# A change to a kernel

A Trainium2 kernel in Tile. Each change is traced through the code before it is run; then its result is given, and at the end why.

## The inputs

From the reference program:

~~~python
D_MODEL = 1024
BATCH = 1
SEQ = 512
DEPTH = 2
GRID_W = 64
D_MIX = D_MODEL
N_ATT_HEADS = 8
HEAD_DIM = 64
D_ATT = N_ATT_HEADS * HEAD_DIM
D_LRU = D_MIX - D_ATT
N_LRU_BLOCKS = 8
LRU_BLOCK = D_LRU // N_LRU_BLOCKS
WIN_H_MAX = 8
WIN_W = 16
CONV_LRU = 4
LRU_PAD = (2, 1)
LRU_C = 8.0
D_FF = 3 * D_MODEL
CONV_FFN = 3
D_IN = 3 * D_ATT + 2 * D_LRU
EPS = 1e-6
kernel_name = "hymba_natten_rglru_convffn_encoder"
_drawn_inputs = setup_inputs
def setup_inputs(seed: int = 0) -> dict:
    key = jax.random.key(seed)
    ks = jax.random.split(key, 20)
    f32 = jnp.float32
    nrm = lambda k, shape, s: jax.random.normal(k, shape, f32) * s
    a_c = jax.random.uniform(ks[8], (DEPTH, 2, D_LRU), f32, 0.9, 0.999)
    a0 = a_c ** (1.0 / LRU_C)
    lru_lam = jnp.log(a0) - jnp.log1p(-a0)
    return {
        "x": nrm(ks[0], (BATCH, SEQ, D_MODEL), 1.0),
        "g_mix": 1.0 + nrm(ks[1], (DEPTH, D_MODEL), 0.02),
        "w_in": nrm(ks[2], (DEPTH, D_MODEL, D_IN), D_MODEL ** -0.5),
        "rel_bias": nrm(ks[3], (DEPTH, N_ATT_HEADS, 2 * WIN_H_MAX - 1, 2 * WIN_W - 1), 0.5),
        "conv_lru_w": nrm(ks[4], (DEPTH, CONV_LRU, D_LRU), CONV_LRU ** -0.5),
        "conv_lru_b": nrm(ks[5], (DEPTH, D_LRU), 0.01),
        "lru_w": nrm(ks[6], (DEPTH, 2, 2, N_LRU_BLOCKS, LRU_BLOCK, LRU_BLOCK), LRU_BLOCK ** -0.5),
        "lru_b": nrm(ks[7], (DEPTH, 2, 2, D_LRU), 0.1),
        "lru_lam": lru_lam,
        "g_att": 1.0 + nrm(ks[9], (DEPTH, D_ATT), 0.02),
        "g_rec": 1.0 + nrm(ks[10], (DEPTH, D_LRU), 0.02),
        "w_out": nrm(ks[11], (DEPTH, D_MIX, D_MODEL), (2.0 * D_MIX) ** -0.5),
        "g_ffn": 1.0 + nrm(ks[12], (DEPTH, D_MODEL), 0.02),
        "w_up": nrm(ks[13], (DEPTH, D_MODEL, 2 * D_FF), D_MODEL ** -0.5),
        "conv_ffn_w": nrm(ks[14], (DEPTH, CONV_FFN, D_FF), CONV_FFN ** -0.5),
        "conv_ffn_b": nrm(ks[15], (DEPTH, D_FF), 0.01),
        "w_down": nrm(ks[16], (DEPTH, D_FF, D_MODEL), (2.0 * D_FF) ** -0.5),
        "g_final": 1.0 + nrm(ks[17], (D_MODEL,), 0.02),
    }
def setup_inputs(seed=0):
    import zlib
    import numpy as np
    out = dict(_drawn_inputs(seed))
    spreads = {}
    factors = {'g_att': 4.346, 'g_rec': 4.649, 'g_ffn': 4.16, 'conv_ffn_b': 8.0, 'g_final': 2.866}
    for name, (base, spread) in spreads.items():
        noise = np.random.default_rng([zlib.crc32(name.encode()), seed]).standard_normal(out[name].shape)
        drawn = base * np.exp(spread * noise) if base else spread * noise
        out[name] = __import__('jax').numpy.asarray(drawn.astype(out[name].dtype))
    for name, factor in factors.items():
        out[name] = (out[name] * factor).astype(out[name].dtype)
    return out
~~~

## The kernel

This version passes the check below.

~~~python
import math
from contextlib import ExitStack
import concourse.bass as bass
import concourse.tile as tile
from concourse import mybir
from concourse.masks import make_identity
from concourse._compat import with_exitstack
F32 = mybir.dt.float32
F32R = mybir.dt.float32r
AF = mybir.ActivationFunctionType
ALU = mybir.AluOpType
P = 128
D = 1024
T = 512
L = 2
H = 8
GW = 64
ROWS = T // GW
ND = D // P
DFF = 3 * D
NJ = DFF // P
DA = 512
NA = DA // P
EPS = 1e-6
MASKED = -1e30
HALF = NJ // 2
BLOCKS = [(0, 24, 0), (8, 32, 192), (24, 32, 192), (40, 24, 448)]
NBIAS = 640
def weight_plan():
    plan = []
    for l in range(L):
        def pairs(w, k0, nk, ms):
            for k in range(k0, k0 + nk, 2):
                plan.append((w, l, [(k + a, m) for a in range(2) for m in ms]))
        def column(w, m):
            plan.append((w, l, [(k, m) for k in range(8)]))
        pairs("w_in", 0, 8, [12, 13, 14, 15])
        for i in range(4):
            column("w_in", i)
            column("w_in", 4 + i)
            if i < 2:
                plan.append(("gate", l, [(2 * i + a, dg) for a in range(2) for dg in range(4)]))
        for i in range(8, 12):
            column("w_in", i)
        for i in range(16, 20):
            column("w_in", i)
        pairs("w_out", 0, 8, [0, 1, 2, 3])
        for m in range(4, 8):
            column("w_out", m)
        for hf in range(2):
            j0 = hf * HALF
            for j in range(j0, j0 + HALF):
                if j == 0:
                    pairs("w_up", 0, 8, [0, NJ, 1, NJ + 1])
                elif j > 1:
                    column("w_up", j)
                    column("w_up", NJ + j)
            pairs("w_down", j0, HALF, [0, 1, 2, 3])
            seq = [(j0 + k, m) for m in range(4, 8) for k in range(HALF)]
            for i in range(0, len(seq), 8):
                plan.append(("w_down", l, seq[i:i + 8]))
    return plan
COLS = {}
NCOLS = 0
for _l in range(L):
    for _n, _k in (("g_mix", 8), ("g_att", 4), ("g_rec", 4), ("g_ffn", 8), ("conv_lru_w", 16),
                   ("conv_lru_b", 4), ("conv_ffn_w", 72), ("conv_ffn_b", 24)):
        COLS[_n, _l] = NCOLS
        NCOLS += _k
for _n, _k in (("lru_b", 32), ("lru_lam", 16), ("g_final", 8)):
    COLS[_n] = NCOLS
    NCOLS += _k
@with_exitstack
def encoder(ctx: ExitStack, tc: tile.TileContext, x_d, w_d, cols_d, bias_d, out_d):
    nc = tc.nc
    plan = weight_plan()
    def pool(name, bufs, space=None):
        kw = {"space": space} if space is not None else {}
        return ctx.enter_context(tc.tile_pool(name=name, bufs=bufs, **kw))
    const = pool("const", 1)
    p_x = pool("p_x", 1)
    p_xg = pool("p_xg", 16)
    p_h = pool("p_h", 24)
    p_fb = pool("p_fb", 4)
    p_w4 = pool("p_w4", 1)
    p_t = pool("p_t", 12)
    p_r = pool("p_r", 3)
    p_s = pool("p_s", 8)
    p_raw = pool("p_raw", 4)
    p_hi = pool("p_hi", 4)
    p_lo = pool("p_lo", 4)
    p_b = pool("p_b", 2)
    PS = bass.MemoryType.PSUM
    ps_mm = pool("ps_mm", 3, PS)
    ps_s = pool("ps_s", 2, PS)
    ps_pt = pool("ps_pt", 2, PS)
    ps_o = pool("ps_o", 1, PS)
    def big(pl, tag, name, dt=F32):
        return pl.tile([P, T], dt, tag=tag, name=name)
    def psum(pl, name):
        return pl.tile([P, T], F32, tag="ps", name=name)
    def group_banks(which, name):
        if which == 0:
            return [psum(pl, f"{name}{i}") for i, pl in enumerate((ps_s, ps_s, ps_pt, ps_pt))]
        return [psum(pl, f"{name}{i}") for i, pl in enumerate((ps_mm, ps_mm, ps_mm, ps_o))]
    def f32(ap):
        return ap.bitcast(F32)
    def urgent(i=1):
        return tc.high_priority(offset=150) if i else ExitStack()
    raws, halves = {}, {}
    state = {"load": 0, "split": 0, "use": 0}
    AHEAD_LOAD, AHEAD_SPLIT = 6, 3
    def load_to(n):
        while state["load"] < min(n, len(plan)):
            i = state["load"]
            raws[i] = p_raw.tile([P, 1024], F32, tag="raw", name=f"raw{i}")
            nc.sync.dma_start(raws[i], w_d[i])
            state["load"] += 1
    def split_to(n):
        while state["split"] < min(n, len(plan)):
            i = state["split"]
            load_to(i + 1)
            raw = raws.pop(i)
            hi = p_hi.tile([P, 1024], F32R, tag="hi", name=f"hi{i}")
            lo = p_lo.tile([P, 1024], F32R, tag="lo", name=f"lo{i}")
            with urgent(i):
                nc.scalar.activation(hi, raw, AF.Copy)
                nc.vector.tensor_tensor(out=lo, in0=raw, in1=f32(hi), op=ALU.subtract)
            halves[i] = (hi, lo)
            state["split"] += 1
    def chunk(w, l, first):
        i = state["use"]
        assert plan[i][0] == w and plan[i][1] == l and plan[i][2][0] == first, (plan[i], w, l, first)
        split_to(i + 1 + AHEAD_SPLIT)
        load_to(i + 1 + AHEAD_LOAD)
        state["use"] += 1
        return halves.pop(i)
    def blk(c, i):
        return c[0][:, i * P:(i + 1) * P], c[1][:, i * P:(i + 1) * P]
    def mm3(ps, a, b, start, stop):
        nc.tensor.matmul(ps, a[0], b[0], start=start, stop=False)
        nc.tensor.matmul(ps, a[0], b[1], start=False, stop=False)
        nc.tensor.matmul(ps, a[1], b[0], start=False, stop=stop)
    def gemm_group(banks, w, l, k0, nk, ms, rhs, before_last=None):
        for k in range(0, nk, 2):
            if k == nk - 2 and before_last:
                before_last()
            rs = [rhs(k + a) for a in range(2)]
            c = chunk(w, l, (k0 + k, ms[0]))
            for a in range(2):
                for i in range(4):
                    mm3(banks[i], blk(c, 4 * a + i), rs[a], k + a == 0, k + a == nk - 1)
    def gemm_column(ps, w, l, m, rhs):
        c = chunk(w, l, (0, m))
        for k in range(8):
            mm3(ps, blk(c, k), rhs[k], k == 0, k == 7)
    cols = const.tile([P, NCOLS], F32, name="cols")
    x = []
    for k in range(ND):
        x.append(p_x.tile([P, T], F32, tag=f"x{k}", name=f"x{k}"))
    nc.scalar.dma_start(cols, cols_d)
    for k in range(ND):
        nc.sync.dma_start(x[k], x_d[k])
        if k % 2 == 0:
            load_to(k // 2 + 1)
    def col(name, i, l=None):
        o = COLS[name if l is None else (name, l)] + i
        return cols[:, o:o + 1]
    ones = const.tile([P, P], F32, name="ones")
    nc.gpsimd.memset(ones, 1.0)
    eps = const.tile([P, 1], F32, name="eps")
    nc.gpsimd.memset(eps, EPS)
    expo = const.tile([P, 4], F32, name="expo")
    nc.gpsimd.memset(expo, -0.5)
    ident = const.tile([P, P], F32, name="ident")
    make_identity(nc, ident)
    NL = 16
    lam = cols[:, COLS["lru_lam"]:COLS["lru_lam"] + NL]
    sp = const.tile([P, NL], F32, name="sp")
    spn = const.tile([P, NL], F32, name="spn")
    half_b = const.tile([P, 32], F32, name="half_b")
    def prepare_decay():
        e = const.tile([P, NL], F32, name="sp_e")
        s = const.tile([P, NL], F32, name="sp_s")
        s2 = const.tile([P, NL], F32, name="sp_s2")
        q = const.tile([P, NL], F32, name="sp_q")
        y = const.tile([P, NL], F32, name="sp_y")
        nc.vector.tensor_scalar(out=y, in0=lam, scalar1=-1.0, scalar2=None, op0=ALU.mult)
        nc.vector.tensor_tensor(out=s, in0=y, in1=lam, op=ALU.max)
        nc.scalar.activation(e, s, AF.Exp, scale=-1.0)
        nc.vector.tensor_scalar(out=s2, in0=e, scalar1=2.0, scalar2=None, op0=ALU.add)
        nc.vector.reciprocal(q, s2)
        nc.vector.tensor_tensor(out=s, in0=e, in1=q, op=ALU.mult)
        nc.vector.tensor_tensor(out=s2, in0=s, in1=s, op=ALU.mult)
        nc.vector.tensor_scalar(out=q, in0=s2, scalar1=1.0 / 17, scalar2=1.0 / 15, op0=ALU.mult, op1=ALU.add)
        for n in (13, 11, 9, 7, 5, 3, 1):
            nc.vector.tensor_tensor(out=q, in0=q, in1=s2, op=ALU.mult)
            nc.vector.tensor_scalar(out=q, in0=q, scalar1=1.0 / n, scalar2=None, op0=ALU.add)
        nc.vector.scalar_tensor_tensor(out=s, in0=s, scalar=2.0, in1=q, op0=ALU.mult, op1=ALU.mult)
        nc.vector.scalar_tensor_tensor(out=s, in0=y, scalar=0.0, in1=s, op0=ALU.max, op1=ALU.add)
        nc.vector.tensor_scalar(out=sp, in0=s, scalar1=4.0, scalar2=None, op0=ALU.mult)
        nc.vector.tensor_scalar(out=spn, in0=s, scalar1=-4.0, scalar2=None, op0=ALU.mult)
        nc.vector.tensor_scalar(out=half_b, in0=cols[:, COLS["lru_b"]:COLS["lru_b"] + 32],
                                scalar1=0.5, scalar2=None, op0=ALU.mult)
    def scaled_split(pl, tag, src, g, name):
        hi = big(pl, tag, name + "h", F32R)
        lo = big(pl, tag, name + "l", F32R)
        nc.scalar.activation(hi, src, AF.Copy, scale=g)
        nc.vector.scalar_tensor_tensor(out=lo, in0=src, scalar=g, in1=f32(hi), op0=ALU.mult, op1=ALU.subtract)
        return hi, lo
    def plain_split(pl, tag, src, name):
        hi = big(pl, tag, name + "h", F32R)
        lo = big(pl, tag, name + "l", F32R)
        nc.scalar.activation(hi, src, AF.Copy)
        nc.vector.tensor_tensor(out=lo, in0=src, in1=f32(hi), op=ALU.subtract)
        return hi, lo
    class Stats:
        def __init__(self, name):
            self.name = name
            self.acc = None
        def add(self, src):
            if self.acc is None:
                self.acc = big(p_r, "acc", self.name + "_acc")
                nc.scalar.activation(self.acc, src, AF.Square)
            else:
                sq = big(p_t, "t", self.name + "_sq")
                nc.scalar.activation(sq, src, AF.Square)
                nc.vector.tensor_tensor(out=self.acc, in0=self.acc, in1=sq, op=ALU.add)
        def columns(self, n):
            ps = psum(ps_mm, self.name + "_cps")
            for s in range(4):
                nc.tensor.matmul(ps[:, s:s + 1], self.acc[:, s * P:(s + 1) * P], ones[:, 0:1], start=True, stop=True)
            self.ms = p_s.tile([P, 4], F32, tag="ms", name=self.name + "_ms")
            nc.vector.tensor_scalar(out=self.ms, in0=ps[:, 0:4], scalar1=1.0 / n, scalar2=EPS,
                                    op0=ALU.mult, op1=ALU.add)
            self.r = p_s.tile([P, 4], F32, tag="rr", name=self.name + "_r")
            nc.gpsimd.tensor_tensor(out=self.r, in0=self.ms, in1=expo, op=ALU.pow)
            return self.r
        def rows(self, c):
            dg = big(p_t, "t", self.name + "_dg")
            for s in range(4):
                nc.vector.tensor_scalar(out=dg[:, s * P:(s + 1) * P], in0=ident, scalar1=c[:, s:s + 1], scalar2=None,
                                        op0=ALU.mult)
            ps = psum(ps_mm, self.name + "_rps")
            nc.tensor.matmul(ps, ones, dg, start=True, stop=True)
            r = big(p_r, "rb", self.name + "_rb")
            nc.scalar.activation(r, ps, AF.Copy)
            return r
        def rb(self, n):
            return self.rows(self.columns(n))
    def by_column(ap):
        return ap.rearrange("p (c r) -> p r c", r=ROWS)
    def by_row(ap):
        return ap.rearrange("p (r c) -> p r c", r=ROWS)
    class Scaled:
        def __init__(self, which, l):
            self.which, self.l = which, l
            self.st = Stats(f"{which}{l}")
            self.parts = {}
        def split(self, k):
            if k not in self.parts:
                self.parts[k] = scaled_split(p_xg, "xg", x[k], col(self.which, k, self.l),
                                             f"xg_{self.which}{self.l}_{k}")
            return self.parts[k]
        def ready(self, k):
            self.split(k)
            self.st.add(x[k])
    def layer(l, xn):
        xr_ps = group_banks(0, f"xr{l}_")
        rb = None
        def mix_norm():
            nonlocal rb
            if l == 0:
                for k in range(ND):
                    xn.ready(k)
            rb = xn.st.rb(D)
        gemm_group(xr_ps, "w_in", l, 0, 8, [12, 13, 14, 15], xn.split, mix_norm)
        xg = [xn.split(k) for k in range(ND)]
        if l == 0:
            prepare_decay()
        xc, xcs = [], []
        for t in range(4):
            xr = big(p_t, "t", f"xrs{l}_{t}")
            nc.vector.tensor_tensor(out=xr, in0=xr_ps[t], in1=rb, op=ALU.mult)
            c = big(p_h, "h", f"xc{l}_{t}")
            w = [col("conv_lru_w", 4 * k + t, l) for k in range(4)]
            nc.vector.tensor_scalar(out=c, in0=xr, scalar1=w[2], scalar2=col("conv_lru_b", t, l),
                                    op0=ALU.mult, op1=ALU.add)
            for dst, src, k in (((2, T), (0, T - 2), 0), ((1, T), (0, T - 1), 1), ((0, T - 1), (1, T), 3)):
                nc.vector.scalar_tensor_tensor(out=c[:, dst[0]:dst[1]], in0=xr[:, src[0]:src[1]], scalar=w[k],
                                               in1=c[:, dst[0]:dst[1]], op0=ALU.mult, op1=ALU.add)
            xc.append(c)
            xcs.append(plain_split(p_h, "h", c, f"xcs{l}_{t}"))
        fb = [None] * 4
        def lru_gates(t0, c):
            work = []
            four = p_w4.tile([P, 4 * T], F32, tag="w4", name=f"w4{l}{t0}")
            for t in (t0, t0 + 1):
                for d in range(2):
                    th_g = []
                    for g in range(2):
                        ps = psum(ps_mm, f"gp{l}{t}{d}{g}")
                        mm3(ps, blk(c, 4 * (t - t0) + 2 * d + g), xcs[t], True, True)
                        o = big(p_t, "t", f"gt{l}{t}{d}{g}") if g else four[:, len(work) * T:(len(work) + 1) * T]
                        i = ((l * 2 + d) * 2 + g) * 4 + t
                        nc.scalar.activation(o, ps, AF.Tanh, scale=0.5, bias=half_b[:, i:i + 1])
                        th_g.append(o)
                    tr, ti = th_g
                    i = (l * 2 + d) * 4 + t
                    a = big(p_t, "t", f"a{l}{t}{d}")
                    nc.scalar.activation(a, tr, AF.Exp, scale=spn[:, i:i + 1], bias=spn[:, i:i + 1])
                    nc.scalar.activation(tr, tr, AF.Tanh, scale=sp[:, i:i + 1], bias=sp[:, i:i + 1])
                    a2 = big(p_t, "t", f"a2{l}{t}{d}")
                    nc.scalar.activation(a2, a, AF.Square)
                    nc.vector.scalar_tensor_tensor(out=tr, in0=a2, scalar=1.0, in1=tr, op0=ALU.add, op1=ALU.mult)
                    nc.vector.scalar_tensor_tensor(out=ti, in0=ti, scalar=1.0, in1=xc[t], op0=ALU.add, op1=ALU.mult)
                    work.append((t, d, a, tr, ti))
            nc.scalar.activation(four, four, AF.Sqrt, scale=0.25)
            for t, d, a, w, ti in work:
                nc.vector.tensor_tensor(out=ti, in0=ti, in1=w, op=ALU.mult)
                if d == 0:
                    fb[t] = big(p_fb, "fb", f"fb{l}{t}")
                    nc.vector.tensor_tensor_scan(out=fb[t], data0=a, data1=ti, initial=0.0,
                                                 op0=ALU.mult, op1=ALU.add)
                else:
                    nc.vector.tensor_tensor_scan(out=w[:, ::-1], data0=a[:, ::-1], data1=ti[:, ::-1], initial=0.0,
                                                 op0=ALU.mult, op1=ALU.add)
                    nc.vector.tensor_tensor(out=fb[t], in0=fb[t], in1=w, op=ALU.add)
        q, k_ = [], []
        for i in range(4):
            for m, dst, nm in ((i, q, "q"), (4 + i, k_, "k")):
                ps = psum(ps_s if m < 4 else ps_pt, f"{nm}ps{l}{i}")
                gemm_column(ps, "w_in", l, m, xg)
                o = big(p_h, "h", f"{nm}{l}{i}")
                with urgent():
                    nc.vector.scalar_tensor_tensor(out=by_column(o), in0=by_row(ps), scalar=0.125 if m < 4 else 1.0,
                                                   in1=by_row(rb), op0=ALU.mult, op1=ALU.mult)
                dst.append(o)
            if i < 2:
                c = chunk("gate", l, (2 * i, 0))
                lru_gates(2 * i, c)
        vt = []
        for i in range(4):
            ps = psum(ps_s if i % 2 else ps_pt, f"vps{l}{i}")
            gemm_column(ps, "w_in", l, 8 + i, xg)
            o = big(p_h, "h", f"vt{l}{i}")
            with urgent():
                for src, dst, n in ((0, 8, 56), (56, 0, 8)):
                    nc.vector.tensor_tensor(out=by_column(o)[:, :, dst:dst + n], in0=by_row(ps)[:, :, src:src + n],
                                            in1=by_row(rb)[:, :, src:src + n], op=ALU.mult)
            vt.append(o)
        v, ve = [], []
        for s in range(4):
            ps = psum(ps_s if s % 2 else ps_pt, f"vtp{l}{s}")
            for i in range(4):
                nc.tensor.transpose(ps[:, i * P:(i + 1) * P], vt[i][:, s * P:(s + 1) * P], ident)
            if s:
                o = big(p_h, "h", f"v{l}{s}")
                nc.scalar.activation(o, ps, AF.Copy)
                v.append(o)
            else:
                for g in (1, 0):
                    o = big(p_h, "h", f"ve{l}{g}")
                    nc.vector.tensor_copy(o[0:64], ps[64 * g:64 * g + 64])
                    ve.append(o)
        rec_stats = Stats(f"rec{l}")
        att_stats = Stats(f"att{l}")
        recs = [None] * 4
        atts = [None] * 4
        def gate_tile(t):
            ps = psum(ps_mm, f"gate{l}{t}")
            gemm_column(ps, "w_in", l, 16 + t, xg)
            z = big(p_t, "t", f"z{l}{t}")
            nc.vector.tensor_tensor(out=z, in0=ps, in1=rb, op=ALU.mult)
            s = big(p_t, "t", f"zs{l}{t}")
            nc.scalar.activation(s, z, AF.Square)
            nc.vector.tensor_scalar(out=s, in0=s, scalar1=0.044715, scalar2=1.0, op0=ALU.mult, op1=ALU.add)
            nc.vector.tensor_tensor(out=s, in0=s, in1=z, op=ALU.mult)
            nc.scalar.activation(s, s, AF.Tanh, scale=math.sqrt(2.0 / math.pi))
            nc.vector.scalar_tensor_tensor(out=z, in0=s, scalar=1.0, in1=z, op0=ALU.add, op1=ALU.mult)
            nc.vector.scalar_tensor_tensor(out=fb[t], in0=fb[t], scalar=0.5, in1=z, op0=ALU.mult, op1=ALU.mult)
            rec_stats.add(fb[t])
        def finish_rec():
            f = p_s.tile([P, 4], F32, tag="f", name=f"f{l}")
            nc.vector.tensor_tensor(out=f, in0=att_stats.ms, in1=att_stats.r, op=ALU.mult)
            nc.vector.tensor_tensor(out=f, in0=f, in1=rec_stats.r, op=ALU.mult)
            rr = rec_stats.rows(f)
            for t in range(4):
                nc.vector.scalar_tensor_tensor(out=fb[t], in0=fb[t], scalar=col("g_rec", t, l), in1=rr,
                                               op0=ALU.mult, op1=ALU.mult)
                recs[t] = plain_split(p_xg, "xg", fb[t], f"rec{l}{t}")
        o_ps = [None]
        def scores(h):
            p0 = 64 * (h % 2)
            bt = p_b.tile([P, NBIAS], F32, tag="bias", name=f"bias{l}{h}")
            nc.sync.dma_start(bt, bias_d[l, h])
            qt = q[h // 2][p0:p0 + 64, :]
            kt = k_[h // 2][p0:p0 + 64, :]
            pr = [None] * 4
            mx = p_s.tile([P, 4], F32, tag="mx", name=f"mx{l}{h}")
            sm = p_s.tile([P, 4], F32, tag="sm", name=f"sm{l}{h}")
            for pair in ((1, 2), (0, 3)):
                ps = psum(ps_s, f"s{l}{h}{pair[0]}")
                st_ = big(p_t, "t", f"p{l}{h}{pair[0]}")
                for n, b in enumerate(pair):
                    kc0, w, bo = BLOCKS[b]
                    nk = ROWS * w
                    reg = ps[:, n * 256:n * 256 + nk]
                    nc.tensor.matmul(reg, qt[:, b * P:(b + 1) * P], kt[:, ROWS * kc0:ROWS * (kc0 + w)],
                                     start=True, stop=True)
                    s = st_[:, n * 256:n * 256 + nk]
                    nc.vector.tensor_tensor_reduce(out=s, in0=reg, in1=bt[:, bo:bo + nk], scale=1.0, scalar=-3e38,
                                                   op0=ALU.add, op1=ALU.max, accum_out=mx[:, b:b + 1])
                    pr[b] = s
            nc.vector.tensor_scalar(out=mx, in0=mx, scalar1=-1.0, scalar2=None, op0=ALU.mult)
            for b in (1, 2, 0, 3):
                nc.scalar.activation(pr[b], pr[b], AF.Exp, bias=mx[:, b:b + 1], accum_out=sm[:, b:b + 1])
            nc.vector.reciprocal(sm, sm)
            for b in (1, 2, 0, 3):
                nc.vector.tensor_scalar(out=pr[b], in0=pr[b], scalar1=sm[:, b:b + 1], scalar2=None, op0=ALU.mult)
            return pr
        def values(h, pr):
            p0 = 64 * (h % 2)
            ch = slice(64 * h, 64 * h + 64)
            pt1 = psum(ps_pt, f"pt1{l}{h}")
            for n, (b, c0) in enumerate(((1, 0), (1, 16), (2, 0), (2, 16))):
                nc.tensor.transpose(pt1[:, n * P:(n + 1) * P], pr[b][:, 8 * c0:8 * c0 + P], ident)
            t1 = big(p_t, "t", f"pt1s{l}{h}")
            nc.scalar.activation(t1, pt1, AF.Copy)
            pt2 = psum(ps_pt, f"pt2{l}{h}")
            for n, (b, c0, w) in enumerate(((0, 8, 16), (3, 0, 16), (0, 0, 8), (3, 16, 8))):
                nc.tensor.transpose(pt2[:8 * w, n * P:(n + 1) * P], pr[b][:, 8 * c0:8 * (c0 + w)], ident)
            t2 = big(p_t, "t", f"pt2s{l}{h}")
            nc.vector.tensor_copy(t2[:, 0:256], pt2[:, 0:256])
            nc.scalar.activation(t2[0:64, 256:512], pt2[0:64, 256:512], AF.Copy)
            if h % 2 == 0:
                o_ps[0] = psum(ps_o, f"o{l}{h}")
            o = o_ps[0]
            def pv(b, terms):
                for n, (vt, pt) in enumerate(terms):
                    nc.tensor.matmul(o[p0:p0 + 64, b * P:(b + 1) * P], vt, pt, start=n == 0, stop=n == 1)
            pv(1, ((v[0][:, ch], t1[:, 0:P]), (v[1][:, ch], t1[:, P:2 * P])))
            pv(2, ((v[1][:, ch], t1[:, 2 * P:3 * P]), (v[2][:, ch], t1[:, 3 * P:4 * P])))
            pv(0, ((v[0][:, ch], t2[:, 0:P]), (ve[0][0:64, ch], t2[0:64, 2 * P:3 * P])))
            pv(3, ((v[2][:, ch], t2[:, P:2 * P]), (ve[1][0:64, ch], t2[0:64, 3 * P:4 * P])))
            if h % 2:
                i = h // 2
                hi = big(p_h, "h", f"atth{l}{i}", F32R)
                lo = big(p_h, "h", f"attl{l}{i}", F32R)
                g = col("g_att", i, l)
                at = big(p_t, "t", f"att{l}{i}")
                nc.vector.tensor_copy(by_row(at), by_column(o))
                nc.scalar.activation(hi, at, AF.Copy, scale=g)
                nc.vector.scalar_tensor_tensor(out=lo, in0=at, scalar=g, in1=f32(hi), op0=ALU.mult, op1=ALU.subtract)
                atts[i] = (hi, lo)
                att_stats.add(at)
        pr = {0: scores(0)}
        gate_tile(0)
        pr[1] = scores(1)
        for h in range(H):
            if h + 2 < H:
                pr[h + 2] = scores(h + 2)
            values(h, pr.pop(h))
            if h < 3:
                gate_tile(h + 1)
            if h == 4:
                rec_stats.columns(DA)
        ra = None
        def att_norm():
            nonlocal ra
            att_stats.columns(DA)
            finish_rec()
            ra = att_stats.rows(att_stats.r)
        def add_scaled(m, ps, r, nm):
            u = big(p_t, "t", nm)
            nc.vector.tensor_tensor(out=u, in0=ps, in1=r, op=ALU.mult)
            nc.vector.tensor_tensor(out=x[m], in0=x[m], in1=u, op=ALU.add)
        banks = group_banks(0, f"oa{l}")
        for k in range(0, 8, 2):
            if k == 2:
                att_norm()
            rs = atts if k < 4 else recs
            c = chunk("w_out", l, (k, 0))
            for a in range(2):
                for i in range(4):
                    mm3(banks[i], blk(c, 4 * a + i), rs[(k + a) % 4], k + a == 0, k + a == 7)
        xn2 = Scaled("g_ffn", l)
        for m in range(4):
            add_scaled(m, banks[m], ra, f"oas{l}{m}")
            xn2.ready(m)
        for m in range(4, 8):
            ps = psum(ps_mm, f"ob{l}{m}")
            gemm_column(ps, "w_out", l, m, atts + recs)
            add_scaled(m, ps, ra, f"oas{l}{m}")
            xn2.ready(m)
        rbf = [None]
        hs = {}
        def mlp_tile(j, pa, pl_):
            ua = big(p_t, "t", f"ua{l}{j}")
            nc.vector.tensor_tensor(out=ua, in0=pa, in1=rbf[0], op=ALU.mult)
            c = big(p_t, "t", f"uc{l}{j}")
            w = [col("conv_ffn_w", NJ * k + j, l) for k in range(3)]
            nc.vector.tensor_scalar(out=c, in0=ua, scalar1=w[1], scalar2=None, op0=ALU.mult)
            nc.vector.scalar_tensor_tensor(out=c[:, 1:], in0=ua[:, :T - 1], scalar=w[0], in1=c[:, 1:],
                                           op0=ALU.mult, op1=ALU.add)
            nc.vector.scalar_tensor_tensor(out=c[:, :T - 1], in0=ua[:, 1:], scalar=w[2], in1=c[:, :T - 1],
                                           op0=ALU.mult, op1=ALU.add)
            nc.scalar.activation(c, c, AF.Gelu_apprx_tanh, bias=col("conv_ffn_b", j, l))
            nc.vector.tensor_tensor(out=c, in0=pl_, in1=c, op=ALU.mult)
            hs[j] = plain_split(p_h, "h", c, f"h{l}_{j}")
        def ffn_norm():
            rbf[0] = xn2.st.rb(D)
        xn_next = Scaled("g_mix", l + 1)
        for hf in range(2):
            j0 = hf * HALF
            for j in range(j0, j0 + HALF):
                if j == 0:
                    banks = group_banks(0, f"up{l}")
                    gemm_group(banks, "w_up", l, 0, 8, [0, NJ, 1, NJ + 1], xn2.split, ffn_norm)
                    xg2 = [xn2.split(k) for k in range(ND)]
                    mlp_tile(0, banks[0], banks[1])
                    mlp_tile(1, banks[2], banks[3])
                elif j > 1:
                    pa = psum(ps_mm, f"pa{l}{j}")
                    gemm_column(pa, "w_up", l, j, xg2)
                    pl_ = psum(ps_s if j % 2 else ps_pt, f"pl{l}{j}")
                    gemm_column(pl_, "w_up", l, NJ + j, xg2)
                    mlp_tile(j, pa, pl_)
            def summed(m, ps):
                add_scaled(m, ps, rbf[0], f"dns{l}{hf}{m}")
                if hf == 1:
                    if l + 1 < L:
                        xn_next.ready(m)
                    else:
                        xn_next.st.add(x[m])
            banks = group_banks(0, f"dn{l}{hf}")
            gemm_group(banks, "w_down", l, j0, HALF, [0, 1, 2, 3], lambda k: hs[j0 + k])
            for m in range(4):
                summed(m, banks[m])
            n = 0
            for m in range(4, 8):
                ps = psum(ps_mm, f"dn{l}{hf}{m}")
                for k in range(HALF):
                    if n % 8 == 0:
                        c = chunk("w_down", l, (j0 + k, m))
                    mm3(ps, blk(c, n % 8), hs[j0 + k], k == 0, k == HALF - 1)
                    n += 1
                summed(m, ps)
        return xn_next
    xn = Scaled("g_mix", 0)
    for l in range(L):
        xn = layer(l, xn)
    rf = xn.st.rb(D)
    for k in range(ND):
        o = big(p_t, "t", f"out{k}")
        nc.vector.scalar_tensor_tensor(out=o, in0=x[k], scalar=col("g_final", k), in1=rf, op0=ALU.mult, op1=ALU.mult)
        (nc.sync if k % 2 else nc.scalar).dma_start(out_d[k], o)
def lay_out(inputs):
    import numpy as np
    a = {k: np.asarray(v) for k, v in inputs.items()}
    x_t = np.ascontiguousarray(a["x"][0].T).reshape(ND, P, T)
    blocks = {}
    for n in ("w_in", "w_out", "w_up", "w_down"):
        w = a[n]
        blocks[n] = w.reshape(L, w.shape[1] // P, P, w.shape[2] // P, P).transpose(0, 1, 3, 2, 4)
    gate = np.zeros((L, 4, 4, P, P), np.float32)
    for s in range(2):
        for d in range(2):
            for g in range(2):
                gate[:, :, 2 * d + g, 64 * s:64 * s + 64, 64 * s:64 * s + 64] = a["lru_w"][:, d, g, s::2]
    blocks["gate"] = gate
    plan = weight_plan()
    w_s = np.empty((len(plan), P, 8, P), np.float32)
    for i, (n, l, bs) in enumerate(plan):
        for b, (k, m) in enumerate(bs):
            w_s[i, :, b] = blocks[n][l, k, m]
    w_s = w_s.reshape(len(plan), P, 8 * P)
    cols = np.zeros((P, NCOLS), np.float32)
    def put(o, v):
        v = v.reshape(-1, P)
        cols[:, o:o + v.shape[0]] = v.T
    for l in range(L):
        for n in ("g_mix", "g_att", "g_rec", "g_ffn", "conv_lru_w", "conv_lru_b", "conv_ffn_w", "conv_ffn_b"):
            put(COLS[n, l], a[n][l])
    for n in ("lru_b", "lru_lam", "g_final"):
        put(COLS[n], a[n])
    rel = a["rel_bias"]
    bias = np.full((L, H, 16, ROWS, NBIAS), MASKED, np.float32)
    for q0, (kc0, w, bo) in ((0, BLOCKS[0]), (16, BLOCKS[1]), (48, BLOCKS[3])):
        part = bias[..., bo:bo + ROWS * w].reshape(L, H, 16, ROWS, w, ROWS)
        for qr in range(ROWS):
            for c in range(16):
                qc = q0 + c
                s = min(max(qc - 8, 0), GW - 16)
                win = rel[:, :, 7 - qr:15 - qr, s - qc + 15:s - qc + 31]
                part[:, :, c, qr, s - kc0:s - kc0 + 16, :] = win.transpose(0, 1, 3, 2)
        bias[..., bo:bo + ROWS * w] = part.reshape(L, H, 16, ROWS, ROWS * w)
    bias = bias.reshape(L, H, P, NBIAS)
    return {"in_x": x_t, "in_w": w_s, "in_cols": cols, "in_bias": bias}
def kernel(**inputs):
    import numpy as np
    import concourse.bacc as bacc
    from concourse.bass_utils import run_bass_kernel_spmd
    nc = bacc.Bacc("TRN2", target_bir_lowering=False, num_devices=1)
    arrays = lay_out(inputs)
    args = [nc.dram_tensor(n, v.shape, mybir.dt.from_np(v.dtype), kind="ExternalInput").ap()
            for n, v in arrays.items()]
    args.append(nc.dram_tensor("out_y", (ND, P, T), F32, kind="ExternalOutput").ap())
    with tile.TileContext(nc) as tc:
        encoder(tc, *args)
    r = run_bass_kernel_spmd(nc, [arrays], core_ids=[0])
    y = r.results[0]["out_y"].reshape(D, T)
    return np.ascontiguousarray(y.T).reshape(1, T, D)
~~~

## The check

Each version is built for the chip and then run in the instruction-level simulator with its race detector on. The run must end, and the outputs must be finite and agree with the reference within bounds. A version can fail by a data race, a semaphore race, a deadlock, NaN or inf, wrong values, a read of memory that it has not written, or a refusal by the build. The simulator fills memory that was never written with NaN and refuses most reads of bytes that still belong to an earlier tile. Tile gives a tile its slot at its first write; tiles of one tag take their slots in the order in which the code first writes them, while other ready work may be reordered; a deadlock over slots is found when the kernel is built. The race detector takes semaphore waits and drains, with what follows from them, as order. Queue order serves between TensorE's matmuls and transposes, except in the row-tile case below; on another engine it does not order a compute instruction's write after an earlier compute instruction's read, whatever the distance. It also counts as data races, when nothing orders them, two engines on one PSUM bank and 32-partition quadrant, reads included; two matmuls from different row tiles of one tiling mode into one bank and quadrant; and two Pool instructions in which different Q7 cores both read or both write the same 16 partitions, the cores being counted from each operand's start partition. A wait on an engine's compute instruction covers its earlier compute instructions. Most reads of SBUF or PSUM bytes last written under another tensor's name are refused, padding included.

## Change 1, to the kernel above

~~~diff
--- before.py
+++ after.py
@@ -26,6 +26,7 @@
 HALF = NJ // 2
 BLOCKS = [(0, 24, 0), (8, 32, 192), (24, 32, 192), (40, 24, 448)]
 NBIAS = 640
+MIX_ORDER = (8, 16, 9, 17, 18, 10, 19, 11)
 def weight_plan():
     plan = []
     for l in range(L):
@@ -40,9 +41,7 @@
             column("w_in", 4 + i)
             if i < 2:
                 plan.append(("gate", l, [(2 * i + a, dg) for a in range(2) for dg in range(4)]))
-        for i in range(8, 12):
-            column("w_in", i)
-        for i in range(16, 20):
+        for i in MIX_ORDER:
             column("w_in", i)
         pairs("w_out", 0, 8, [0, 1, 2, 3])
         for m in range(4, 8):
@@ -217,7 +216,7 @@
     class Stats:
         def __init__(self, name):
             self.name = name
-            self.acc = None
+            self.acc = self.ms = self.r = None
         def add(self, src):
             if self.acc is None:
                 self.acc = big(p_r, "acc", self.name + "_acc")
@@ -339,30 +338,20 @@
             if i < 2:
                 c = chunk("gate", l, (2 * i, 0))
                 lru_gates(2 * i, c)
-        vt = []
-        for i in range(4):
-            ps = psum(ps_s if i % 2 else ps_pt, f"vps{l}{i}")
+        v = [None] * 4
+        def value_tile(i):
+            ps = psum(ps_mm, f"vps{l}{i}")
             gemm_column(ps, "w_in", l, 8 + i, xg)
             o = big(p_h, "h", f"vt{l}{i}")
             with urgent():
                 for src, dst, n in ((0, 8, 56), (56, 0, 8)):
                     nc.vector.tensor_tensor(out=by_column(o)[:, :, dst:dst + n], in0=by_row(ps)[:, :, src:src + n],
                                             in1=by_row(rb)[:, :, src:src + n], op=ALU.mult)
-            vt.append(o)
-        v, ve = [], []
-        for s in range(4):
-            ps = psum(ps_s if s % 2 else ps_pt, f"vtp{l}{s}")
-            for i in range(4):
-                nc.tensor.transpose(ps[:, i * P:(i + 1) * P], vt[i][:, s * P:(s + 1) * P], ident)
-            if s:
-                o = big(p_h, "h", f"v{l}{s}")
-                nc.scalar.activation(o, ps, AF.Copy)
-                v.append(o)
-            else:
-                for g in (1, 0):
-                    o = big(p_h, "h", f"ve{l}{g}")
-                    nc.vector.tensor_copy(o[0:64], ps[64 * g:64 * g + 64])
-                    ve.append(o)
+            tp = psum(ps_mm, f"vtp{l}{i}")
+            for s in range(4):
+                nc.tensor.transpose(tp[:, s * P:(s + 1) * P], o[:, s * P:(s + 1) * P], ident)
+            v[i] = big(p_h, "h", f"v{l}{i}")
+            nc.scalar.activation(v[i], tp, AF.Copy)
         rec_stats = Stats(f"rec{l}")
         att_stats = Stats(f"att{l}")
         recs = [None] * 4
@@ -408,6 +397,10 @@
                     reg = ps[:, n * 256:n * 256 + nk]
                     nc.tensor.matmul(reg, qt[:, b * P:(b + 1) * P], kt[:, ROWS * kc0:ROWS * (kc0 + w)],
                                      start=True, stop=True)
+                for n, b in enumerate(pair):
+                    kc0, w, bo = BLOCKS[b]
+                    nk = ROWS * w
+                    reg = ps[:, n * 256:n * 256 + nk]
                     s = st_[:, n * 256:n * 256 + nk]
                     nc.vector.tensor_tensor_reduce(out=s, in0=reg, in1=bt[:, bo:bo + nk], scale=1.0, scalar=-3e38,
                                                    op0=ALU.add, op1=ALU.max, accum_out=mx[:, b:b + 1])
@@ -421,7 +414,7 @@
             return pr
         def values(h, pr):
             p0 = 64 * (h % 2)
-            ch = slice(64 * h, 64 * h + 64)
+            vh = [v[h // 2][:, s * P + p0:s * P + p0 + 64] for s in range(4)]
             pt1 = psum(ps_pt, f"pt1{l}{h}")
             for n, (b, c0) in enumerate(((1, 0), (1, 16), (2, 0), (2, 16))):
                 nc.tensor.transpose(pt1[:, n * P:(n + 1) * P], pr[b][:, 8 * c0:8 * c0 + P], ident)
@@ -432,17 +425,18 @@
                 nc.tensor.transpose(pt2[:8 * w, n * P:(n + 1) * P], pr[b][:, 8 * c0:8 * (c0 + w)], ident)
             t2 = big(p_t, "t", f"pt2s{l}{h}")
             nc.vector.tensor_copy(t2[:, 0:256], pt2[:, 0:256])
-            nc.scalar.activation(t2[0:64, 256:512], pt2[0:64, 256:512], AF.Copy)
+            nc.scalar.activation(t2[0:64, 256:384], pt2[0:64, 384:512], AF.Copy)
+            nc.scalar.activation(t2[64:128, 256:384], pt2[0:64, 256:384], AF.Copy)
             if h % 2 == 0:
                 o_ps[0] = psum(ps_o, f"o{l}{h}")
             o = o_ps[0]
             def pv(b, terms):
                 for n, (vt, pt) in enumerate(terms):
                     nc.tensor.matmul(o[p0:p0 + 64, b * P:(b + 1) * P], vt, pt, start=n == 0, stop=n == 1)
-            pv(1, ((v[0][:, ch], t1[:, 0:P]), (v[1][:, ch], t1[:, P:2 * P])))
-            pv(2, ((v[1][:, ch], t1[:, 2 * P:3 * P]), (v[2][:, ch], t1[:, 3 * P:4 * P])))
-            pv(0, ((v[0][:, ch], t2[:, 0:P]), (ve[0][0:64, ch], t2[0:64, 2 * P:3 * P])))
-            pv(3, ((v[2][:, ch], t2[:, P:2 * P]), (ve[1][0:64, ch], t2[0:64, 3 * P:4 * P])))
+            pv(1, ((vh[1], t1[:, 0:P]), (vh[2], t1[:, P:2 * P])))
+            pv(2, ((vh[2], t1[:, 2 * P:3 * P]), (vh[3], t1[:, 3 * P:4 * P])))
+            pv(0, ((vh[1], t2[:, 0:P]), (vh[0][64:128], t2[64:128, 2 * P:3 * P])))
+            pv(3, ((vh[3], t2[:, P:2 * P]), (vh[0][0:64], t2[0:64, 2 * P:3 * P])))
             if h % 2:
                 i = h // 2
                 hi = big(p_h, "h", f"atth{l}{i}", F32R)
@@ -454,17 +448,21 @@
                 nc.vector.scalar_tensor_tensor(out=lo, in0=at, scalar=g, in1=f32(hi), op0=ALU.mult, op1=ALU.subtract)
                 atts[i] = (hi, lo)
                 att_stats.add(at)
-        pr = {0: scores(0)}
-        gate_tile(0)
-        pr[1] = scores(1)
+        order = list(MIX_ORDER)
+        def filler():
+            if order:
+                i = order.pop(0)
+                value_tile(i - 8) if i < 16 else gate_tile(i - 16)
+                if 19 not in order and rec_stats.r is None:
+                    rec_stats.columns(DA)
+        pr = {0: scores(0), 1: scores(1)}
+        filler()
+        filler()
         for h in range(H):
             if h + 2 < H:
                 pr[h + 2] = scores(h + 2)
             values(h, pr.pop(h))
-            if h < 3:
-                gate_tile(h + 1)
-            if h == 4:
-                rec_stats.columns(DA)
+            filler()
         ra = None
         def att_norm():
             nonlocal ra
~~~

### Trace

1. The hunks in order.
- `MIX_ORDER = (8, 16, 9, 17, 18, 10, 19, 11)` is added, and `weight_plan` uses it for `w_in` columns 8–11 and 16–19.
- `Stats` starts with `ms` and `r` at None.
- `value_tile(i)` replaces the `vt`, `v` and `ve` loops. It takes `vps` and `vtp` from `ps_mm`, and `vt` and `v[i]` from tag `h`. The `ve` copies go.
- `scores` issues both matmuls of a pair before both reduces.
- `values` slices `vh[s]` from `v[h // 2]`. Two ScalarE copies fill `t2[0:64, 256:384]` and `t2[64:128, 256:384]`. The `pv` operands change.
- `filler` pops `MIX_ORDER`, twice before the head loop and once after each head.

2. Does the use order match the plan, and does each `v[i]` exist in time? The pops run: 8 and 16 before the loop; 9 after h=0; 17 after h=1; 18 after h=2; 10 after h=3; 19 after h=4; 11 after h=5; none after h=6 and 7. `value_tile` asks for column `8 + i` and `gate_tile` for `16 + t`, so the assert in `chunk` sees the plan's order. Head 0 needs `v[0]`, made before the loop. Head 2 needs `v[1]`, made after h=0. Head 4 needs `v[2]`, made after h=3. Head 6 needs `v[3]`, made after h=5. No slice meets None.

3. Does `rec_stats.columns` see all four tiles? `19 not in order` first holds in the call that has just run `gate_tile(3)`; tiles 0, 1 and 2 came earlier. `columns` sets `self.r`, so the call after h=5 skips it. `finish_rec` finds `rec_stats.r` set.

4. Is the value layout right? `vt` holds channels of tile i on partitions and tokens by column, with grid columns 56–63 at positions 0–7 and grid columns 0–55 at positions 8–63. Both writes together cover 64 × 8 = 512 columns. Transpose s puts tokens 128s..128s+127 on partitions, so `v[i][:, s*P + c]` is channel 128i + c. Head 5 takes `v[2]` with p0 = 64: channels 320–383, equal to the old `slice(64*5, 64*5+64)`. The old `v[0..2]` were s = 1..3, which are now `vh[1..3]`. Four single transposes into disjoint columns of `tp` accumulate nothing, and `v[i]` is written whole by the copy before `pv` reads it.

5. Are the edge terms paired correctly? In block s=0, partitions 0–63 are grid columns 56–63 and partitions 64–127 are grid columns 0–7. `pt2[0:64, 256:384]` is `(0, 0, 8)`, block 0's keys at columns 0–7. It lands in `t2[64:128, 256:384]`, and `pv(0)` pairs it with `vh[0][64:128]`. `pt2[0:64, 384:512]` is `(3, 16, 8)`, keys at 40 + 16 = 56 to 63. It lands in `t2[0:64, 256:384]`, paired with `vh[0][0:64]`. Both operands of each matmul start on the same partition. `t2[:, 384:512]` is neither written nor read, and the copies read only partitions 0–63 of the narrow transposes. The arithmetic agrees with the old version.

6. Do the `pt2` readers collide? VectorE reads `pt2[:, 0:256]` and ScalarE reads two slices of the same bank. Tile serializes a same-bank pair of two engines within one tensor, which orders them. The second ScalarE copy reads 64 partitions from 0 and writes 64 partitions from 64, both quadrant-aligned; the Trainium skill does not say whether ScalarE restricts that shift, so a refusal is not counted on.

7. Can slots lock? Tag `h` has 24: after the gates release `xc` and `xcs`, the live set is at most 8 for q and k, 4 for `v`, 1 for `vt` and 8 for `atts`, 21 in all. Tag `t` has 12: at h=1 three score sets hold 6, plus `t1`, `t2`, `at` and `sq`, which is 10. A `gate_tile` holds 3 beside 4 score tiles. `value_tile` uses 2 of the 3 `ps_mm` banks, each freed by its own reader. Tag `acc` holds `rec` and `att`, 2 of 3. For the tags and banks counted here, every request has a slot whose release precedes it in the code.

8. The split loop in `scores`: both matmuls of a pair write one `ps_s` bank, columns 0–255 and 256–511 for (1, 2), 0–191 and 256–447 for (0, 3). Both read `qt` and `kt` from the same p0, so they share a row tile. The second `start=True` clears bits, not data, so the first region is intact when the reduce reads it.

9. Which row tiles now write `o`? For h=0, p0 = 0, all eight `pv` matmuls write `o[0:64, ...]`, the single `ps_o` bank, quadrants 0 and 1. The last four are:
- `pv(0)` n=0: `vh[1]`, 128 rows, columns 0–127.
- `pv(0)` n=1: `vh[0][64:128]`, 64 rows from partition 64, columns 0–127.
- `pv(3)` n=0: `vh[3]`, 128 rows, columns 384–511.
- `pv(3)` n=1: `vh[0][0:64]`, 64 rows from partition 0, columns 384–511.
The Trainium skill, "TensorE: Matmul & The Clock Gate", says the row tile follows from where the operands start in SBUF. The second and fourth are both 64 × 64, at row 64 and row 0. Before the change both started at partition 0, through `ve[0][0:64]` and `ve[1][0:64]`; removing `ve` removes that.

10. Does anything order that pair? The Trainium skill, "PSUM — Partial Sum Buffer", says different row tiles may not access one bank at once and software must synchronize them; disjoint columns do not help. Tile gives two TensorE instructions queue order only, and the check does not accept queue order across row tiles. The fourth matmul waits on the ScalarE copies into `v[0]` and `t2[0:64, 256:384]`. Those follow the `tp` and `pt2` transposes, all earlier than the second matmul. No reader of `o` comes between them: the first is `tensor_copy(by_row(at), by_column(o))` at h=1. No wait of the fourth follows from the completion of the second. The 128-row matmul between them has another tile shape, but it is neither a semaphore wait nor a drain, the two things the check takes as order. The pair matches the stated race: one tiling mode, different row tiles, one bank, the same quadrants.

11. Across heads, h=1 writes quadrants 2 and 3, apart from h=0's, and repeats the same pair there. Head 2 takes a new `o` only after the VectorE read releases the slot.

12. Weighing. Plan order, layout, slots and written regions all close. The one open fault is the pair `vh[0][64:128]` and `vh[0][0:64]` into bank `o`, present on every schedule and first met at layer 0, head 0. The doubt is whether the intervening 128-row matmul counts as order; the stated rules do not grant that. The forecast is a data race on the PSUM bank between two row tiles.

Verdict before the run: it fails with a data race (chance of passing: 33 in 100).

### Result

The version failed with a data race.

~~~text
PsumBankConflict: PSUM bank conflict (core 0): PE WRITE(o00_1060) and the earlier PE WRITE(o00_1060) both use PSUM bank 7, partitions 0-31, and nothing orders them: the earlier instruction is PE instruction #446 and engine PE is only synchronized with PE instructions through #441. PSUM collision: two Tensor Engine matmuls from different row tiles (stationary operands at SBUF partitions 64 and 0, tiling mode 64x64) write the same PSUM bank quadrant (partitions 0-63 and 0-63) without ordering. The PE array runs different row tiles of one tiling mode concurrently; on trn2 this is NRT error 1004 (PSUM_COLLISION) at 4 or more fp32 columns per matmul and silently wrong sums at 1-2 columns.
Prior Instruction I-1066 :  PE Matmult wait:S[Activation_49]>=104 out=[dt.float32@o00_1060_set:[[512, 64], [1, 128]]] in=[dt.float32@pt2s00_1056_set+33024:[[512, 64], [1, 128]], dt.float32@v00_974_set+32768:[[512, 64], [1, 64]]] start_tensor_calc=False stop_tensor_calc=True tile_size=(64, 64) tile_position=(64, 0) 
Current Instruction I-1068 :  PE Matmult out=[dt.float32@o00_1060_set+384:[[512, 64], [1, 128]]] in=[dt.float32@pt2s00_1056_set+256:[[512, 64], [1, 128]], dt.float32@v00_974_set:[[512, 64], [1, 64]]] start_tensor_calc=False stop_tensor_calc=True tile_size=(64, 64) tile_position=(0, 0) 
~~~

## Trying a fix

Steps 9 and 10 found it: I-1066 is the edge matmul of `pv(0)`, stationary at partition 64, I-1068 that of `pv(3)`, at partition 0. Both are 64x64 into bank 7, partitions 0-63, and PE is synchronized only through #441, short of #446.

~~~diff
--- before.py
+++ after.py
@@ -425,6 +425,7 @@
                 nc.tensor.transpose(pt2[:8 * w, n * P:(n + 1) * P], pr[b][:, 8 * c0:8 * (c0 + w)], ident)
             t2 = big(p_t, "t", f"pt2s{l}{h}")
+            nc.gpsimd.memset(t2[:, 256:512], 0.0)
             nc.vector.tensor_copy(t2[:, 0:256], pt2[:, 0:256])
-            nc.scalar.activation(t2[0:64, 256:384], pt2[0:64, 384:512], AF.Copy)
+            nc.scalar.activation(t2[0:64, 384:512], pt2[0:64, 384:512], AF.Copy)
             nc.scalar.activation(t2[64:128, 256:384], pt2[0:64, 256:384], AF.Copy)
             if h % 2 == 0:
@@ -436,6 +437,6 @@
             pv(1, ((vh[1], t1[:, 0:P]), (vh[2], t1[:, P:2 * P])))
             pv(2, ((vh[2], t1[:, 2 * P:3 * P]), (vh[3], t1[:, 3 * P:4 * P])))
-            pv(0, ((vh[1], t2[:, 0:P]), (vh[0][64:128], t2[64:128, 2 * P:3 * P])))
-            pv(3, ((vh[3], t2[:, P:2 * P]), (vh[0][0:64], t2[0:64, 2 * P:3 * P])))
+            pv(0, ((vh[1], t2[:, 0:P]), (vh[0], t2[:, 2 * P:3 * P])))
+            pv(3, ((vh[3], t2[:, P:2 * P]), (vh[0], t2[:, 3 * P:4 * P])))
             if h % 2:
                 i = h // 2
~~~

Every `pv` matmul now contracts 128 rows, so no two row tiles meet in `o`. Zeros in `t2[0:64, 256:384]` and `t2[64:128, 384:512]` cancel the unwanted half of `vh[0]`, which is finite and written whole. Tile orders the memset before both ScalarE copies. It spans all partitions from 0, so its Q7 cores match the other Pool work. No slot is added. What remains is a fault hidden after head 0, in later fillers or heads. Chance of passing: 88 in 100.

The patched version passed the check.

The pass confirms the forecast in the simulator; the patched version was not run on a chip. The patch cures the fault: all eight `pv` matmuls of a head span 128 rows, so `o` meets a single row tile. It gives up the 64-row edge operands and adds a Pool memset per head, which both ScalarE copies must follow. That "its Q7 cores match the other Pool work" is likely only, since the body of `make_identity` is not printed.

## Why change 1 failed

The rule that decides is in the message and in the Trainium skill, "PSUM — Partial Sum Buffer": different row tiles of one tiling mode may not write one bank and quadrant at once, and software must order them. The original kernel was protected because `ve[0][0:64]` and `ve[1][0:64]` both started at partition 0, one row tile, where queue order serves.

On a chip such a collision gives error 1004 at 4 or more fp32 columns, and these write 128; whether this pair overlaps despite the 128-row matmul between them is not run.

The trace in hindsight. The forecast was right, by the cause that steps 9 and 10 give. Two details are false. Step 10 says the fourth matmul waits on the ScalarE copies, but the message shows it with no wait of its own; the ScalarE wait is on the second. Step 7 counts `sq` at h=1, where the first `att_stats.add` takes `acc` instead, so tag `t` holds 9 there and reaches 10 first at h=3. Neither changes the forecast. The result settles the doubt of step 12: the 128-row matmul between the two does not count as order for the checker. It also settles the point left open in step 6: the build accepted the ScalarE copy from `pt2[0:64, 256:384]` into `t2[64:128, 256:384]`. The patched version keeps that copy and the pairing of step 5, with block 0's edge keys against rows 64–127 of `vh[0]` and block 3's against rows 0–63, and its values agree with the reference.

To carry over. When a change alters where a matmul's operands start in SBUF or how many rows they have, for example by slicing a tile in place of a copy that began at partition 0, list the start partition and tile size of every matmul that writes the same PSUM bank and quadrants. Two row tiles of one tiling mode there need a wait or a drain between them, separate banks or quadrants, different tiling modes or a common row tile, even at disjoint columns.
